# A change to a kernel

A Trainium2 kernel in raw Bass. Each change is traced through the code before it is run; then its result is given, and at the end why.

## The inputs

From the reference program:

~~~python
D_MODEL = 1024
BATCH = 1
SEQ = 1024
DEPTH = 1
DEC_BATCH = 8
DEC_SEQ = 4
PAST_LEN = 8192
PAGE_SIZE = 128
EPS = 1e-6
R_WIDTH = D_MODEL
R_HEAD = 64
R_HEADS = R_WIDTH // R_HEAD
R_DECAY_LORA = 64
R_AAA_LORA = 64
R_GATE_LORA = 128
R_COLS = 3 * R_WIDTH + R_DECAY_LORA + R_AAA_LORA + R_GATE_LORA
R_LN_EPS = 64e-5
S5_WIDTH = D_MODEL
S5_GROUP = 16
S5_GROUPS = S5_WIDTH // S5_GROUP
S5_STATE = 64
M_WIDTH = 2 * D_MODEL
M_HEAD = 64
M_HEADS = M_WIDTH // M_HEAD
M_GROUPS = 4
M_HPG = M_HEADS // M_GROUPS
M_STATE = 128
M_CONV = 4
M_CONV_DIM = M_WIDTH + 2 * M_GROUPS * M_STATE
SSD_CHUNK = 128
MEM_LEN = 256
XA_HEADS = 4
XA_HEAD_DIM = D_MODEL // XA_HEADS
D_FF = 4 * D_MODEL
N_BRANCH = 3
IN_SIZES = (N_BRANCH * D_MODEL, R_COLS, S5_WIDTH, M_WIDTH, M_CONV_DIM, M_HEADS)
IN_COLS = sum(IN_SIZES)
kernel_name = 'hybrid_rwkv7_s5_ssd_memxattn_step'
~~~

The reference program's inputs, by name, type and shape:

~~~text
x_prompt: float32 [1, 1024, 1024]
x_sample: float32 [8, 4, 1024]
cache_mem_k: float32 [1, 8, 256, 4, 256]
cache_mem_v: float32 [1, 8, 256, 4, 256]
state_rwkv: float32 [1, 8, 16, 64, 64]
state_rwkv_shift: float32 [1, 8, 3328]
state_s5_re: float32 [1, 8, 64, 64]
state_s5_im: float32 [1, 8, 64, 64]
state_conv: float32 [1, 8, 3, 3072]
state_ssm: float32 [1, 8, 32, 64, 128]
mem_prompt: float32 [1, 256, 1024]
norm_mix_pre: float32 [1, 1024]
norm_mix_post: float32 [1, 1024]
norm_xa_pre: float32 [1, 1024]
norm_xa_post: float32 [1, 1024]
norm_mlp_pre: float32 [1, 1024]
norm_mlp_post: float32 [1, 1024]
norm_mem: float32 [1, 1024]
w_in: float32 [1, 1024, 12576]
w_out: float32 [1, 1024, 1024]
rwkv_mu: float32 [1, 3328]
rwkv_w0: float32 [1, 1024]
rwkv_w2: float32 [1, 64, 1024]
rwkv_a0: float32 [1, 1024]
rwkv_a2: float32 [1, 64, 1024]
rwkv_g2: float32 [1, 128, 1024]
rwkv_k_k: float32 [1, 1024]
rwkv_k_a: float32 [1, 1024]
rwkv_r_k: float32 [1, 16, 64]
rwkv_ln_w: float32 [1, 1024]
rwkv_ln_b: float32 [1, 1024]
w_out_rwkv: float32 [1, 1024, 1024]
s5_a_re: float32 [1, 64, 64]
s5_a_im: float32 [1, 64, 64]
s5_log_dt: float32 [1, 64]
s5_b_re: float32 [1, 64, 64, 16]
s5_b_im: float32 [1, 64, 64, 16]
s5_c_re: float32 [1, 64, 16, 64]
s5_c_im: float32 [1, 64, 16, 64]
s5_d: float32 [1, 1024]
s5_w_glu: float32 [1, 1024, 1024]
w_out_s5: float32 [1, 1024, 1024]
m_conv_w: float32 [1, 4, 3072]
m_conv_b: float32 [1, 3072]
m_dt_bias: float32 [1, 32]
m_a_log: float32 [1, 32]
m_d: float32 [1, 32]
m_norm: float32 [1, 2048]
w_out_mamba: float32 [1, 2048, 1024]
xa_wq: float32 [1, 1024, 1024]
xa_wk: float32 [1, 1024, 1024]
xa_wv: float32 [1, 1024, 1024]
xa_wo: float32 [1, 1024, 1024]
mlp_w1: float32 [1, 1024, 4096]
mlp_w2: float32 [1, 4096, 1024]
~~~

## The kernel

This version passes the check below. Parts that the changes do not touch are left out, as marked.

~~~python
from contextlib import ExitStack
import concourse.bass as bass
from concourse import mybir
F32 = mybir.dt.float32
F32R = mybir.dt.float32r
I32 = mybir.dt.int32
ACT = mybir.ActivationFunctionType
ALU = mybir.AluOpType
AX = mybir.AxisListType
P = 128
D = 1024
KD = D // P
SEQ = 1024
NB = 8
TS = 4
NS = NB * TS
NT = SEQ + NS
# ... lines 18 to 21 left out
MW = 2 * D
MZ = MW // P
# ... lines 24 to 59 left out
        rows = ctx.enter_context(nc.sbuf_tensor("vec_rows", [P, 3, P], F32))
# ... lines 61 to 96 left out
def weave(*streams):
    due = [next(s, None) for s in streams]
    while any(t is not None for t in due):
        i = min((i for i, t in enumerate(due) if t is not None), key=lambda i: due[i])
        due[i] = next(streams[i], None)
# ... lines 102 to 110 left out
        S = lambda n: k.keep(f"pw_{n}")
# ... lines 112 to 122 left out
        self.first, self.last, self.pace = self.edges[part], self.edges[part + 1], pace
        return self
    def at(self, b, c=0.0):
# ... lines 126 to 166 left out
    def multiply(self, pe):
        for b in range(self.first, self.last):
            n, hi, lo = self.width(b), self.hi[:, b % 2], self.lo[:, b % 2]
            for c, (t0, m) in enumerate(chunks3()):
                e = 3 * b + c
                ps = self.banks[e % len(self.banks)]
                yield self.at(b, c)
                if c == 0:
                    pe.wait_ge(self.w_lo, b + 1)
                if e >= len(self.banks):
                    pe.wait_ge(self.off, e - len(self.banks) + 1)
                for q in range(KD):
                    for j, (w, x) in enumerate(((hi, 0), (hi, 1), (lo, 0))):
                        last = self.nc.tensor.matmul(ps[0:n, 0:m], w[:, q, 0:n], self.pair[x][:, q, t0:t0 + m],
                                                     start=q == 0 and j == 0, stop=q == KD - 1 and j == 2)
                last.then_inc(self.product, 1)
# ... lines 183 to 192 left out
def column_blocks(W, dst, func=ACT.Copy):
# ... lines 194 to 199 left out
    ts, tt, stt = nc.vector.tensor_scalar, nc.vector.tensor_tensor, nc.vector.scalar_tensor_tensor
# ... lines 201 to 221 left out
class S5Input:
    def __init__(self, k, ctx, pair, split):
        self.k, self.nc, self.pair = k, k.nc, pair
        S = lambda n: k.sem(f"s5u_{n}")
# ... lines 226 to 265 left out
    def evacuate(self, act):
        n = 0
        for s in range(2):
            for i in range(Q5 + 1):
# ... lines 270 to 272 left out
                if i < Q5:
                    if s and i == 0:
                        act.wait_ge(self.stored, 16)
                    dst = self.out[:, :].rearrange("p (g t c) -> p g t c", t=Q5, c=GC)[:, :, i, :]
# ... lines 277 to 283 left out
    def tensor(self, pe):
        n = 0
        for s in range(2):
            for i in range(Q5 + 1):
                yield self.at(s, i)
                rows = P if i < Q5 else NS
                at = slice(i, SEQ, Q5) if i < Q5 else slice(SEQ, NT)
                if n >= 6:
                    pe.wait_ge(self.off, n - 5)
                for q in range(KD):
                    if i == 0:
                        pe.wait_ge(self.w_lo, 8 * s + q + 1)
                    for j, (w, x) in enumerate(((self.hi, 0), (self.hi, 1), (self.lo, 0))):
                        last = self.nc.tensor.matmul(self.banks[n % 6][0:rows, :], self.pair[x][:, q, at], w[q],
                                                     start=q == 0 and j == 0, stop=q == KD - 1 and j == 2)
                    if i == Q5 and s == 0 and q < KD - 1:
                        last.then_inc(self.freed, 1)
                last.then_inc(self.product, 1)
                n += 1
class S5Params:
    def __init__(self, k, v, ctx):
        self.k, self.v, self.nc = k, v, k.nc
        S = lambda n: k.sem(f"s5p_{n}")
        self.rows_in, self.b_in, self.c_in, self.stated, self.d_in = S("rows_in"), S("b_in"), S("c_in"), S("states_in"), S("d_in")
        self.turned, self.turned_off, self.reduced, self.sines, self.spread = S("turned"), S("turned_off"), S("reduced"), S("sines"), S("spread")
        def sb(name, shape):
            return ctx.enter_context(k.nc.sbuf_tensor(f"s5p_{name}", shape, F32))
        self.rows, self.dtr = sb("rows", [PAIRS, 3, P]), sb("dt_rows", [PAIRS, 2])
# ... lines 312 to 314 left out
    def sync(self, sp):
# ... lines 316 to 322 left out
        for i, n in enumerate(("s5_c_re", "s5_c_im")):
            src = w[n][0].rearrange("(a g) c p -> (g c) a p", g=8)
            for half in range(2):
                sp.dma_start(self.cr[:, i, :, 64 * half:64 * half + 64], src).then_inc(self.c_in, 16)
        for i, n in enumerate(("s5_b_re", "s5_b_im")):
            src = w[n][0].rearrange("(q h) p c -> h p q c", h=2)
# ... lines 329 to 365 left out
        tt, ts = nc.vector.tensor_tensor, nc.vector.tensor_scalar
# ... lines 367 to 470 left out
        self.k, self.v, self.nc, self.at = k, v, k.nc, at
        S = lambda n: k.sem(f"s5w_{n}")
# ... lines 473 to 475 left out
        k, v, tt = self.k, self.v, self.nc.vector.tensor_tensor
# ... lines 477 to 511 left out
        k, v, nc, bank = self.k, self.v, self.nc, self.k.bank[5]
# ... lines 513 to 535 left out
        v, bank, activation = self.v, self.k.bank[5], self.nc.scalar.activation
# ... lines 537 to 560 left out
class S5Scan:
    def __init__(self, k, v, at):
        self.k, self.v, self.nc, self.at = k, v, k.nc, at
        S = lambda n: k.sem(f"s5s_{n}")
# ... lines 565 to 568 left out
        self.t_turned, self.t_off, self.squared, self.cubed, self.gate, self.gated, self.stored = (
            S(n) for n in ("t_turned", "t_off", "squared", "cubed", "gate", "gated", "stored"))
        self.out_turned, self.out_off, self.out = S("out_turned"), S("out_off"), S("out")
    def sync(self, sp):
        k, v = self.k, self.v
        for z in range(ZS):
# ... lines 575 to 581 left out
            for t in range(TS):
                src = k.us_dram[t:NS:TS, z * P:(z + 1) * P].rearrange("b (g c) -> b g c", c=GC)
# ... lines 584 to 599 left out
        k, v, nc, bank = self.k, self.v, self.nc, self.k.bank
# ... lines 601 to 687 left out
        v, bank, activation = self.v, self.k.bank, self.nc.scalar.activation
# ... lines 689 to 731 left out
    def tables(self, dve):
        v, tt = self.v, self.nc.vector.tensor_tensor
        rc, rs, pw2 = v.rc, v.rs, v.pw2
# ... lines 735 to 763 left out
        k, v, nc, tt, bank = self.k, self.v, self.nc, self.nc.vector.tensor_tensor, self.k.bank
# ... lines 765 to 837 left out
        def sb(name, shape):
            return ctx.enter_context(nc.sbuf_tensor(f"s5_{name}", shape, F32))
# ... lines 840 to 859 left out
        v.U, v.uT, v.rc, v.rs, v.G = sb("U", [P, 2, ZG * P]), sb("uT", [P, ZG, 144]), sb("rc", [P, QP, P]), sb("rs", [P, QP, P]), sb("G", [P, 2, QP, P])
        v.A, v.B, v.ta_, v.tb_ = sb("A", [P, QP, P]), sb("B", [P, QP, P]), sb("ta", [P, QP * 64]), sb("tb", [P, QP * 64])
        v.ab, v.tmp, v.ca, v.wb = sb("ab", [P, 2, QP, 8, GC]), sb("tmp", [P, QP, 9, GC]), sb("ca", [P, 2, 2, QP, 9, GC]), sb("wb", [P, 2, 2, QP, P])
        v.yr, v.pw2, v.sa, v.sb = sb("yr", [NB, TS, P]), sb("pw2", [P, 4, QP]), sb("sa", [P, NB, QP]), sb("sb", [P, NB, QP])
        period = 78.0
        at = lambda z, part: (0.65 + z + part) * period
# ... lines 866 to 965 left out
EACH = {w: sum(w in who for _, who in INVERSION) for w in "va"}
# ... lines 967 to 977 left out
        S = lambda n: k.sem(f"rp_{n}")
        self.in_, self.lw, self.w_sig, self.la, self.a_ready, self.mixed, self.k_sq, self.k_sum = (
            S("in"), S("lw"), S("w_sig"), S("la"), S("a_ready"), S("mixed"), S("k_sq"), S("k_sum"))
        self.zeroed, self.scaled, self.a_scaled = S("zeroed"), S("scaled"), S("a_scaled")
# ... lines 982 to 998 left out
        k, v, bank = self.k, self.v, self.k.bank[7]
        j, n = divmod(r, 2)
        at, T = slice(n * RW, (n + 1) * RW), v.T
# ... lines 1002 to 1025 left out
        k, v, bank, activation = self.k, self.v, self.k.bank[7], self.nc.scalar.activation
# ... lines 1027 to 1062 left out
        tt, ts, stt = self.nc.vector.tensor_tensor, self.nc.vector.tensor_scalar, self.nc.vector.scalar_tensor_tensor
# ... lines 1064 to 1167 left out
        tt, copy, v = self.nc.vector.tensor_tensor, self.nc.vector.tensor_copy, self.v
# ... lines 1169 to 1228 left out
        S = lambda n: k.sem(f"rs_{n}")
# ... lines 1230 to 1322 left out
        S = lambda n: k.sem(f"rf_{n}")
        self.summed, self.centred, self.squared, self.varsum, self.logged, self.rstd, self.gate, self.gated, self.stored = (
            S("summed"), S("centred"), S("squared"), S("varsum"), S("logged"), S("rstd"), S("gate"), S("gated"), [S("stored0"), S("stored1")])
    def tensor(self, pe, r, slot, bon_off, y_off):
        if not 0 <= r < ROUNDS:
            return
        k, v, bank = self.k, self.v, self.k.bank[7]
        j, n = divmod(r, 2)
        if slot == 15:
            pe.wait_ge(bon_off, min(ROUNDS, r + 4))
            if r:
                pe.wait_ge(self.gated, r)
            pe.wait_ge(y_off, r + 1)
            heads(self.nc.tensor.matmul, bank, v.centre, v.y[:, r % 2, :], start=True, stop=True).then_inc(self.summed, 1)
        elif slot == 19:
            pe.wait_ge(self.centred, r + 1)
            pe.wait_ge(self.squared, r + 1)
            heads(self.nc.tensor.matmul, bank, v.ones, v.F[0], start=True, stop=True).then_inc(self.varsum, 1)
        elif slot == 23:
            pe.wait_ge(self.logged, r + 1)
            self.nc.tensor.matmul(bank[:, :], v.g2[:, j * P:(j + 1) * P], v.lora[:, 1, n * RW:(n + 1) * RW], start=True, stop=True).then_inc(self.gate, 1)
# ... lines 1344 to 1346 left out
        k, v, bank = self.k, self.v, self.k.bank[7]
        tt, ts, stt = self.nc.vector.tensor_tensor, self.nc.vector.tensor_scalar, self.nc.vector.scalar_tensor_tensor
# ... lines 1349 to 1419 left out
    def __init__(self, W, x, kind, dst, gate=None, prev=None, after=None):
        self.W, self.x, self.kind, self.dst, self.gate, self.prev, self.after = W, x, kind, dst, gate, prev, after
class Sums:
    def __init__(self, k, ctx, tag, pair, inputs, jobs, banks, pace, columns):
        self.k, self.nc, self.pair, self.inputs, self.jobs, self.banks, self.pace, self.columns = k, k.nc, pair, inputs, jobs, banks, pace, columns
        self.base = len(columns.blocks)
        S = lambda n: k.sem(f"{tag}_{n}")
# ... lines 1427 to 1433 left out
        def sb(name, shape, dtype):
            return ctx.enter_context(k.nc.sbuf_tensor(f"{tag}_{name}", shape, dtype))
# ... lines 1436 to 1443 left out
    def at(self, b, c=0.0):
# ... lines 1445 to 1461 left out
        for i, (src, after) in enumerate(self.inputs):
# ... lines 1463 to 1540 left out
    def multiply(self, pe):
        n = len(self.banks)
        for b, j in enumerate(self.jobs):
            for c, (t0, m) in enumerate(chunks3()):
                e = 3 * b + c
                yield self.at(b, c)
                if c == 0 and b:
                    pe.wait_ge(self.w_lo, b)
                if e == 0:
                    pe.wait_ge(self.early_lo, 1)
                elif b == self.first[j.x]:
                    pe.wait_ge(self.x_lo, 3 * j.x + c + 1)
                if e >= n:
                    pe.wait_ge(self.off[e % n], e // n)
                for q in range(KD):
                    if e == 0 and q == 4:
                        pe.wait_ge(self.x_lo, 1)
                    for i, (w, x) in enumerate(((self.hi, 0), (self.hi, 1), (self.lo, 0))):
                        last = self.nc.tensor.matmul(self.banks[e % n][:, 0:m], w[:, self.slot(b), q, :], self.pair[x][:, q, t0:t0 + m],
                                                     start=q == 0 and i == 0, stop=q == KD - 1 and i == 2)
                last.then_inc(self.product, 1)
# ... lines 1562 to 1576 left out
        tt, n, sig = self.nc.vector.tensor_tensor, len(self.banks), 0
# ... lines 1578 to 1606 left out
        S = lambda n: k.sem(f"rx_{n}")
# ... lines 1608 to 1611 left out
        (self.v_in, self.s_in, self.vk_made, self.sa_made, self.vk_used, self.y_made, self.y_out, self.s_out, self.back) = (
            S(n) for n in ("v_in", "s_in", "vk_made", "sa_made", "vk_used", "y_made", "y_out", "s_out", "back"))
        (self.y_turned, self.y_here, self.summed, self.centred, self.squared, self.varsum, self.rstd, self.gate, self.gated, self.out) = (
            S(n) for n in ("y_turned", "y_here", "summed", "centred", "squared", "varsum", "rstd", "gate", "gated", "out"))
# ... lines 1616 to 1664 left out
        k, v, nc, bank = self.k, self.v, self.nc, self.k.bank
# ... lines 1666 to 1754 left out
        k, nc, T, W, bank = self.k, self.nc, self.T, RP * NS, self.k.bank
        tt, ts = nc.vector.tensor_tensor, nc.vector.tensor_scalar
# ... lines 1757 to 1879 left out
        S = lambda n: k.sem(f"tail_{n}")
        self.in_, self.turned, self.copied, self.out = S("in"), S("turned"), S("copied"), S("out")
        self.tile = region[:, 12288:12288 + (RT + MX) * TAIL].rearrange("p (b t) -> p b t", t=TAIL)
        self.rows = region[0:TAIL, 8600:8600 + R_COLS]
# ... lines 1884 to 1905 left out
    def tensor(self, pe, mixed):
        for i, (a, n) in enumerate(self.groups):
            yield self.at(i)
            if i == 0:
                pe.wait_ge(self.in_, 32)
            if i == 1:
                pe.wait_ge(mixed, 1)
            if i >= 2:
                pe.wait_ge(self.copied, i - 1)
            for q in range(n):
                last = self.nc.tensor.transpose(self.k.bank[(3, 0)[i % 2]][0:TAIL, q * P:(q + 1) * P], self.tile[:, a + q, :], self.k.ident[:, :])
            last.then_inc(self.turned, 1)
# ... lines 1918 to 1925 left out
def branch_sums(k, v, columns):
# ... lines 1927 to 1935 left out
    with ExitStack() as ctx:
        pair = Pair(k, ctx, "sum_x")
        region = ctx.enter_context(nc.sbuf_tensor("sum_region", [P, 14144], F32))
# ... lines 1939 to 1941 left out
        samples = RwkvSamples(k, v, region, sums.spare, sums.x_lo, tails)
# ... lines 1943 to 1959 left out
def rwkv(k, v):
    nc = k.nc
    with ExitStack() as ctx:
        def sb(name, shape):
            return ctx.enter_context(nc.sbuf_tensor(f"r_{name}", shape, F32))
# ... lines 1965 to 2007 left out
CH = SEQ // P
class MambaSteps:
    def __init__(self, k, m):
        self.k, self.m, self.nc = k, m, k.nc
        S = lambda n: k.sem(f"mdt_{n}")
# ... lines 2013 to 2015 left out
    def sync(self, sp):
# ... lines 2017 to 2023 left out
        sp.dma_start(k.acum_dram, m.acum).then_inc(self.acum_out, 16)
    def pool(self, pool):
        m = self.m
        yield 2
# ... lines 2028 to 2039 stand in the diff
        k, m, nc = self.k, self.m, self.nc
        tt = nc.vector.tensor_tensor
        t0, t1, ac, asm = m.t0, m.t1, m.acum[:, 0:SEQ].rearrange("h (c t) -> h c t", t=P), m.acum[:, SEQ:NT].rearrange("h (b t) -> h b t", t=TS)
# ... lines 2043 to 2055 left out
        dve.drain().then_inc(self.summed, 1)
# ... lines 2057 to 2078 left out
        tt(m.diag[:, :, :], k.ident[0:32, 0:32].unsqueeze(1).broadcast_to([32, CH, 32]), m.endT[:, 0:8].unsqueeze(2).broadcast_to([32, CH, 32]), ALU.mult)
        dve.drain().then_inc(self.weighed, 1)
        yield 40
# ... lines 2082 to 2088 stand in the diff
        nc.vector.tensor_copy(m.grow_s[:, :, :], k.bank[5][:, :].rearrange("p (a t) -> p a t", t=NS))
        dve.drain().then_inc(self.off, 1)
    def scalar(self, act):
# ... lines 2092 to 2097 left out
        act.wait_ge(self.summed, 1)
# ... lines 2099 to 2111 left out
    def tensor(self, pe):
        k, m, nc = self.k, self.m, self.nc
        yield 28
        pe.wait_ge(self.weighed, 1)
        pe.wait_ge(self.endd, 1)
# ... lines 2117 to 2123 stand in the diff
            f = m.feats[:, a * P:(a + 1) * P]
            nc.tensor.matmul(k.bank[4][:, a:a + 1], f, m.hv[:, 2:3], start=True, stop=True)
            nc.tensor.matmul(k.bank[4][:, MZ + a * NB:MZ + (a + 1) * NB], f, m.endT[:, 8:16], start=True, stop=True)
            last = nc.tensor.matmul(k.bank[5][:, a * NS:(a + 1) * NS], f, m.grow[:, :], start=True, stop=True)
            if a % 4 == 3 and a < MZ - 1:
# ... lines 2129 to 2135 stand in the diff
        (self.conv_in, self.tail_in, self.z_in, self.ab_in, self.conv_turned, self.convd, self.silud, self.rows_turned, self.rows_off, self.segd, self.expd,
         self.mixed, self.diag_done) = (S(n) for n in ("conv_in", "tail_in", "z_in", "ab_in", "conv_turned", "convd", "silud", "rows_turned", "rows_off", "segd",
# ... lines 2138 to 2144 stand in the diff
        return self.LOOP + self.EACH * b
    def last(self):
        return self.loop(NB)
    def tail(self):
        return self.last() - 12
    def sync(self, sp):
# ... lines 2151 to 2153 left out
        sp.dma_start(m.tail[:, :, :], k.proj[R_COLS + MW:ROWS, SEQ:NT].rearrange("(a p) t -> p a t", p=P)).then_inc(self.tail_in, 16)
        sp.dma_start(m.zs[:, :, :], k.proj[R_COLS:R_COLS + MW, SEQ:NT].rearrange("(a p) t -> p a t", p=P)).then_inc(self.z_in, 16)
        for b in range(NB):
            s = b % 2
# ... lines 2158 to 2164 stand in the diff
                yield self.loop(b - 1) + 4
                sp.wait_ge(self.h_out[s], 16 * (b // 2))
            sp.dma_start(m.hb[:, s, :, :], self.state[b].rearrange("(a p) n -> p a n", p=P)).then_inc(self.h_in[s], 16)
            if b >= 1:
                yield self.loop(b) + 0.5
                sp.wait_ge(self.upd_off, 4 * b)
                sp.dma_start(self.out[b - 1].rearrange("(a p) n -> p a n", p=P), m.hb[:, 1 - s, :, :]).then_inc(self.h_out[1 - s], 16)
        yield self.last()
        sp.wait_ge(self.upd_off, 4 * NB)
        sp.dma_start(self.out[NB - 1].rearrange("(a p) n -> p a n", p=P), m.hb[:, 1, :, :]).then_inc(self.h_out[1], 16)
        yield self.tail() + 20
        sp.wait_ge(self.normed, 1)
        sp.dma_start(k.ym_dram[:, :, SEQ:NT], m.ys[:, :, :]).then_inc(self.y_out, 16)
# ... lines 2178 to 2180 left out
        sp.wait_ge(self.y_out, 16)
    def tensor(self, pe):
        k, m, nc, f = self.k, self.m, self.nc, self.FIRST
        cv, bank = m.cv, k.bank
        yield f
        pe.wait_ge(self.steps.off, 1)
        pe.wait_ge(self.conv_in, 16)
        for a in range(MX):
            last = nc.tensor.transpose(bank[a // 12][:, (a % 12) * 24:(a % 12) * 24 + 24], m.crow[:, a * P:(a + 1) * P], k.ident[0:24, 0:24])
# ... lines 2190 to 2206 stand in the diff
                yield self.loop(b) + 1.5 * g
                n = 4 * b + g
                if g == 0:
                    pe.wait_ge(self.h_in[b % 2], 16 * (b // 2 + 1))
                if n >= 2:
                    pe.wait_ge(self.h_off, n - 1)
                for q in range(4):
# ... lines 2214 to 2237 stand in the diff
        for q in range(4):
            last = nc.tensor.matmul(bank[2][:, 0:4 * NS], k.ones[:, :], sq[:, :, q, :], start=q == 0, stop=q == 3)
        last.then_inc(self.summed, 1)
    def scalar(self, act):
        k, m, f, activation = self.k, self.m, self.FIRST, self.nc.scalar.activation
        yield f + 20
        act.wait_ge(self.convd, 1)
        activation(m.cv[:, :, :], m.tmp[:, :, :], ACT.Silu).then_inc(self.silud, 1)
        act.wait_ge(self.z_in, 16)
        activation(m.zs[:, :, :], m.zs[:, :, :], ACT.Silu).then_inc(self.zsil, 1)
# ... lines 2248 to 2253 stand in the diff
                act.wait_ge(self.h_turned, 4 * b + g + 1)
# ... lines 2255 to 2260 stand in the diff
        yield self.tail() + 12
        self.nc.scalar.preload_act_table_set("natural_log_exp_and_others")
        act.wait_ge(self.summed, 1)
        activation(m.rs[:, :], k.bank[2][:, 0:4 * NS], ACT.Ln, bias=k.eps[:, 0:1], scale=1.0 / 512)
        act.drain()
        activation(m.rs[:, :], m.rs[:, :], ACT.Exp, scale=-0.5).then_inc(self.rstd, 1)
    def vector(self, dve):
        k, m, nc, f = self.k, self.m, self.nc, self.FIRST
        tt, cw, pad, bank = nc.vector.tensor_tensor, k.col["m_conv_w"], m.pad, k.bank
        c4, t4 = [x[:, :, :].rearrange("p a (b t) -> p a b t", t=TS) for x in (m.cv, m.tmp)]
# ... lines 2271 to 2276 stand in the diff
        dve.wait_ge(self.conv_turned, 1)
# ... lines 2278 to 2294 left out
        last.then_inc(self.convd, 1)
# ... lines 2296 to 2327 stand in the diff
                for q in range(4):
                    a = 4 * g + q
                    last = nc.vector.scalar_tensor_tensor(out=m.hb[:, b % 2, a, :], in0=m.hb[:, b % 2, a, :], scalar=m.end_s[:, a, b:b + 1],
                                                          in1=bank[4 + g % 2][:, q * P:(q + 1) * P], op0=ALU.mult, op1=ALU.add)
                last.then_inc(self.upd_off, 1)
    def finish_vector(self, dve):
        k, m, nc, bank = self.k, self.m, self.nc, self.k.bank
# ... lines 2335 to 2350 stand in the diff
        tt(ys, ys, m.zs[:, :, :], ALU.mult).then_inc(self.gated, 1)
        yield self.tail() + 9
        dve.wait_ge(self.squared, 1)
# ... lines 2354 to 2356 left out
        dve.wait_ge(self.rstd, 1)
# ... lines 2358 to 2360 left out
        last.then_inc(self.normed, 1)
def mamba_first(k, m, columns):
    nc = k.nc
    with ExitStack() as ctx:
        def sb(name, shape):
            return ctx.enter_context(nc.sbuf_tensor(f"m1_{name}", shape, F32))
        m.hv, m.endT, m.diag = sb("head_vecs", [32, 4]), sb("endT", [32, 16]), sb("diag", [32, CH, 32])
        shared = sb("shared", [P, 7 * NT])
        m.dtT, m.t0, m.t1, m.reset, m.wT, m.dt, m.acum = [shared[0:32, i * NT:(i + 1) * NT] for i in range(7)]
# ... lines 2370 to 2376 stand in the diff
        columns.begin(1, samples.last() / (columns.edges[2] - columns.edges[1]))
# ... lines 2378 to 2386 stand in the diff
                weave(columns.settled(sp), columns.load(sp), columns.store(sp), steps.sync(sp), samples.sync(sp))
            @block.gpsimd
            def _(pool):
                weave(steps.pool(pool))
            @block.tensor
            def _(pe):
                weave(columns.multiply(pe), steps.tensor(pe), samples.tensor(pe))
            @block.scalar
            def _(act):
                weave(columns.high(act), columns.evacuate(act), steps.scalar(act), samples.scalar(act))
            @block.vector
            def _(dve):
                weave(columns.low(dve), steps.vector(dve), samples.vector(dve), samples.finish_vector(dve))
    release(k)
class MambaGroups:
# ... lines 2402 to 2406 left out
        S = lambda n: k.sem(f"mg_{n}")
        two = lambda n: [S(f"{n}{s}") for s in range(2)]
        self.raw_in, self.ab_in, self.z_in = two("raw_in"), two("ab_in"), two("z_in")
        (self.zeroed, self.convd, self.silud, self.turned, self.rows_off, self.bt_off, self.grown, self.segd, self.expd, self.cgrown, self.mixed) = (
            S(n) for n in ("zeroed", "convd", "silud", "turned", "rows_off", "bt_off", "grown", "segd", "expd", "cgrown", "mixed"))
        (self.y_done, self.y_off, self.st_done, self.h_done, self.h_turned, self.h_copied, self.h_stored) = (
            S(n) for n in ("y_done", "y_off", "st_done", "h_done", "h_turned", "h_copied", "h_stored"))
# ... lines 2414 to 2423 left out
    def load_raw(self, sp):
        for ci in range(24):
# ... lines 2426 to 2428 left out
            if ci == 0:
                sp.wait_ge(self.zeroed, 1)
# ... lines 2431 to 2433 left out
            sp.dma_start(self.m.raw[:, s, 3:3 + SEQ], self.k.proj[r:r + P, 0:SEQ]).then_inc(self.raw_in[s], 16)
    def load_decays(self, sp):
        for n in range(self.N):
            g, c = divmod(n, CH)
            yield self.at(n, -1.7)
            if n >= 2:
                sp.wait_ge(self.y_done, n - 1)
            sp.dma_start(self.m.seg[:, n % 2, :, :], self.k.acum_dram[GH * g:GH * g + GH, c * P:(c + 1) * P].partition_broadcast(P)).then_inc(self.ab_in[n % 2], 16)
    def move_z(self, sp):
        for z in range(16):
            g, q = divmod(z, 4)
            yield self.at(8 * g + 8, 0.4 * q - 0.8)
            if z >= 2:
                sp.wait_ge(self.summed, z - 1)
# ... lines 2448 to 2463 left out
    def rows_tensor(self, pe):
        k, m, nc = self.k, self.m, self.nc
        for n in range(self.N):
            g, c = divmod(n, CH)
            cv, t = m.cv[:, g % 2], slice(c * P, (c + 1) * P)
# ... lines 2469 to 2520 left out
    def conv_vector(self, dve):
        k, m = self.k, self.m
        cw, cb = k.col["m_conv_w"], k.col["m_conv_b"]
# ... lines 2524 to 2654 left out
    def norm_scalar(self, act):
        k, m, activation = self.k, self.m, self.nc.scalar.activation
        for g in range(4):
# ... lines 2658 to 2672 left out
            activation(m.rstd[:, :], m.rstd[:, :], ACT.Exp, scale=-0.5).then_inc(self.rstd_ready, 1)
    def grow_pool(self, pool):
        m = self.m
        for n in range(self.N):
# ... lines 2677 to 2682 left out
            pool.tensor_tensor(o, o, m.cv[:, g % 2, 5, c * P:(c + 1) * P].unsqueeze(1).broadcast_to([P, GH, P]), ALU.mult).then_inc(self.cgrown, 1)
def mamba_second(k, m, columns):
    nc = k.nc
    with ExitStack() as ctx:
        def sb(name, shape):
            return ctx.enter_context(nc.sbuf_tensor(f"m2_{name}", shape, F32))
# ... lines 2689 to 2713 left out
def project_and_mamba(k, pair, split):
# ... lines 2715 to 2720 left out
    columns = Columns(k, pair, parts, [k.w["w_out_mamba"][0][0:D, b * P:(b + 1) * P] for b in range(2)], split, k.bank[6:8])
    project_and_s5(k, pair, columns)
# ... lines 2723 to 2729 stand in the diff
    return columns
class BackTimes:
    CHUNKS = ((768, 288), (0, 384), (384, 384))
# ... lines 2733 to 2743 left out
class BackProducts:
# ... lines 2745 to 2776 left out
    def low(self, dve):
        for hu, u, hf, b, raw in self.halves():
            yield self.times.half(hu - 3) + 0.3
            dve.wait_ge(self.w_hi, hu + 1)
            self.nc.vector.tensor_tensor(self.lo[:, hu % 4, :, :], raw, self.hi[:, hu % 4, :, :], ALU.subtract).then_inc(self.w_lo, 1)
    def multiply(self, pe, ready):
        for hu, u, hf, b, raw in self.halves():
            yield self.times.half(hu)
            kk = u // 8
            t0, m = self.times.CHUNKS[kk % 3]
            if b == 0:
                for sem, n in ready[kk][hf]:
                    pe.wait_ge(sem, n)
            pe.wait_ge(self.w_lo, hu + 1)
            if hf == 0 and u >= 2:
                pe.wait_ge(self.off[u % 2], u // 2)
            ps = self.bank(u)[:, 0:m]
            for q in range(4):
                for i, (w, x) in enumerate(((self.hi, 0), (self.hi, 1), (self.lo, 0))):
                    last = self.nc.tensor.matmul(ps, w[:, hu % 4, q, :], self.pair[x][:, 4 * hf + q, t0:t0 + m],
                                                 start=hf == 0 and q == 0 and i == 0, stop=hf == 1 and q == 3 and i == 2)
            last.then_inc(self.product if hf else self.used, 1)
class BackGate:
# ... lines 2800 to 2864 left out
    def high(self, act):
        for p in range(3):
            for h in range(2):
# ... lines 2868 to 2870 left out
                src = self.work[p % 2][:, 4 * h:4 * h + 4, 0:self.times.CHUNKS[p][1]]
                self.nc.scalar.activation(self.part(0, p, h), src, ACT.Copy).then_inc(self.g_hi, 1)
    def low(self, dve):
        for p in range(3):
            for h in range(2):
                yield self.times.off(8 * p + 7) + 3.5 + 2 * h
                dve.wait_ge(self.g_hi, 2 * p + h + 1)
                src = self.work[p % 2][:, 4 * h:4 * h + 4, 0:self.times.CHUNKS[p][1]]
                self.nc.vector.tensor_tensor(self.part(1, p, h), src, self.part(0, p, h), ALU.subtract).then_inc(self.g_lo, 1)
class BackNorms:
    def __init__(self, k, ctx, products, gains):
# ... lines 2882 to 2886 left out
        self.rstd = ctx.enter_context(k.nc.sbuf_tensor("bn_rstd", [P, 384], F32))
# ... lines 2888 to 2949 left out
    def tensor(self, pe):
        for i, s, kk, t, m, end in self.items():
            for b in range(8):
                yield self.times.half(2 * (8 * kk + b) + 3) + 0.1
                pe.wait_ge(self.squared, 8 * i + b + 1)
                if b == 0 and i:
                    pe.wait_ge(self.rstd1, i)
                self.nc.tensor.matmul(self.k.bank[5][:, 0:m], self.k.ones[:, :], self.sq[:, b % 2, 0:m], start=b == 0, stop=b == 7).then_inc(self.summed, 1)
# ... lines 2958 to 3108 left out
class SampleAttention:
# ... lines 3110 to 3138 left out
    def pool(self, pool):
        w = self.k.w
        for j in range(64):
# ... lines 3142 to 3151 left out
            src = w["cache_mem_k" if j < 32 else "cache_mem_v"][0][b, a * P:(a + 1) * P, 2 * pair:2 * pair + 2, :].rearrange("p h d -> p (h d)")
# ... lines 3153 to 3257 left out
class BackMlp:
# ... lines 3259 to 3337 left out
    def multiply(self, pe):
        for v in self.visits:
            for i, (c, n, at) in enumerate(v.chunks):
                t0, m = self.times.CHUNKS[c]
                yield at
                if i == 0:
                    pe.wait_ge(self.w_lo, v.hv + v.halves)
                if v.down:
                    pe.wait_ge(self.h_lo, self.hidden_at[v.e, c])
                elif v.e == 0:
                    pe.wait_ge(self.norms.n_lo, 4 * (4 + c))
                if n >= 4:
                    pe.wait_ge(self.off, n - 3)
                ps, x = self.k.bank[n % 4][:, 0:m], self.hidden if v.down else self.pair
                for q in range(4 * v.halves):
                    s = (v.hv + q // 4) % 4
                    for j, (w, h) in enumerate(((self.pr.hi, 0), (self.pr.hi, 1), (self.pr.lo, 0))):
                        last = self.nc.tensor.matmul(ps, w[:, s, q % 4, :], x[h][:, q, t0:t0 + m], start=q == 0 and j == 0, stop=q == 4 * v.halves - 1 and j == 2)
                last.then_inc(self.product, 1)
# ... lines 3357 to 3420 left out
    def root(self, act):
        activation, rstd = self.nc.scalar.activation, self.norms.rstd
# ... lines 3423 to 3438 left out
    def make(self, dve):
        gain, rstd = self.k.col["norm_mlp_post"], self.norms.rstd
# ... lines 3441 to 3475 left out
    def store(self, sp):
        y, ys = self.k.out["y_prompt"][0], self.k.out["y_sample"].rearrange("b t d -> (b t) d")
# ... lines 3478 to 3486 left out
def back(k, pair):
    nc, w = k.nc, k.w
    with ExitStack() as ctx:
        def sb(name, shape):
            return ctx.enter_context(nc.sbuf_tensor(f"b_{name}", shape, F32))
# ... lines 3492 to 3495 left out
        with nc.sbuf_tensor("b_region", [P, 11940], F32) as region, nc.sbuf_tensor("b_work", [P, 3, KD, 384], F32) as shared:
# ... lines 3497 to 3502 left out
        samples = SampleAttention(k, products, work, region, norms)
# ... lines 3504 to 3542 left out
        def sb(name, shape):
            return ctx.enter_context(k.nc.sbuf_tensor(f"ft_{name}", shape, F32))
# ... lines 3545 to 3563 left out
    def tensor(self, pe):
        transpose, bank = self.nc.tensor.transpose, self.k.bank
        for j in range(8):
            yield self.at(j)
            pe.wait_ge(self.in_[j % 4], 16 * (j // 4 + 1))
            for g in range(2):
                if j:
                    pe.wait_ge(self.off[g], j)
                for q in range(4):
                    last = transpose(bank[g][:, q * P:(q + 1) * P], self.rows[:, j % 4, (4 * g + q) * P:(4 * g + q + 1) * P], self.k.ident[:, :])
                last.then_inc(self.turned, 1)
        yield self.at(8)
        pe.wait_ge(self.s_in, 16)
        pe.wait_ge(self.off[0], 8)
        for q in range(KD):
            last = transpose(bank[0][:, q * NS:(q + 1) * NS], self.srow[:, q * P:(q + 1) * P], self.k.ident[0:NS, 0:NS])
        last.then_inc(self.turned, 1)
# ... lines 3581 to 3648 left out
class FrontMemory:
# ... lines 3650 to 3656 left out
        def sb(name, shape):
            return ctx.enter_context(k.nc.sbuf_tensor(f"fm_{name}", shape, F32))
# ... lines 3659 to 3664 left out
    def sync(self, sp):
# ... lines 3666 to 3675 left out
        dst = [o[name][0, 0].rearrange("(a p) h d -> p a (h d)", p=P) for name in ("mem_k_prompt", "mem_v_prompt")]
# ... lines 3677 to 3810 left out
def build(nc, ins, outs):
# ... lines 3812 to 3814 left out
    with ExitStack() as ctx:
        def sb(name, shape):
            return ctx.enter_context(nc.sbuf_tensor(name, shape, F32))
# ... lines 3818 to 3838 left out
        k.acum_dram = nc.dram_tensor("acum_scratch", [32, NT], F32).ap()
# ... lines 3840 to 3883 left out
~~~

## The check

Each version is built for the chip and then run in the instruction-level simulator with its race detector on. The run must end, and the outputs must be finite and agree with the reference within bounds. A version can fail by a data race, a semaphore race, a deadlock, NaN or inf, wrong values, a read of memory that it has not written, or a refusal by the build. The simulator fills memory that was never written with NaN and refuses most reads of bytes that still belong to an earlier tile.

## Change 1, to the kernel above

~~~diff
--- before.py
+++ after.py
@@ -2028,12 +2028,14 @@
         pool.wait_ge(self.masks, 1)
         for first, pattern, base, mult in ((True, [[-TS, NB], [0, TS]], 0, 1), (False, [[TS, NB], [0, TS]], TS - 1, -1),
                                            (False, [[TS, NB], [1, TS]], 0, -1)):
-            v = m.causal[:, :].rearrange("s (b t) -> s b t", t=TS)
-            pool.affine_select(out=v, in_=v, compare_op=ALU.is_ge, fill=0.0, base=base, pattern=pattern, channel_multiplier=mult)
+            for g in range(4):
+                v = m.causal[g * NS:(g + 1) * NS, :].rearrange("s (b t) -> s b t", t=TS)
+                pool.affine_select(out=v, in_=v, compare_op=ALU.is_ge, fill=0.0, base=base, pattern=pattern, channel_multiplier=mult)
             pool.drain()
         for pattern, base, mult in (([[-TS, NB]], 0, 1), ([[TS, NB]], TS - 1, -1)):
-            pool.affine_select(out=m.mine[:, :], in_=m.mine[:, :], compare_op=ALU.is_ge, fill=0.0, base=base, pattern=pattern,
-                               channel_multiplier=mult)
+            for g in range(4):
+                v = m.mine[g * NS:(g + 1) * NS, :]
+                pool.affine_select(out=v, in_=v, compare_op=ALU.is_ge, fill=0.0, base=base, pattern=pattern, channel_multiplier=mult)
             pool.drain()
         pool.engine_nop().then_inc(self.made, 1)
     def vector(self, dve):
@@ -2082,7 +2084,9 @@
         dve.wait_ge(self.turned, 1)
         for i, dst in enumerate((m.dt_t, m.acum_t, m.w_t)):
             nc.vector.tensor_copy(dst[:, 0:CH, :], k.bank[i][:, 0:256].rearrange("p (c h) -> p c h", c=CH))
-            nc.vector.tensor_copy(dst[0:NS, CH, :], k.bank[i][0:NS, 256:288])
+            for g in range(4):
+                rows = slice(g * NS, (g + 1) * NS)
+                nc.vector.tensor_copy(m.own_s[rows, i, :], k.bank[i][rows, 256 + 8 * g:264 + 8 * g])
         nc.vector.tensor_copy(m.end[:, :, :], k.bank[3][:, 0:256].rearrange("p (c h) -> p c h", c=CH))
         nc.vector.tensor_copy(m.d[:, :], k.bank[4][:, 0:MZ])
         nc.vector.tensor_copy(m.end_s[:, :, :], k.bank[4][:, MZ:MZ + P].rearrange("p (a b) -> p a b", b=NB))
@@ -2117,7 +2121,8 @@
         for i, src in enumerate((m.dt, m.acum, m.wT)):
             for c in range(CH):
                 nc.tensor.transpose(k.bank[i][:, c * 32:(c + 1) * 32], src[:, c * P:(c + 1) * P], k.ident[0:32, 0:32])
-            nc.tensor.transpose(k.bank[i][0:NS, 256:288], src[:, SEQ:NT], k.ident[0:32, 0:32])
+            for g in range(4):
+                nc.tensor.matmul(k.bank[i][g * NS:(g + 1) * NS, 256:288], src[:, SEQ:NT], k.ident[0:32, 0:32], start=True, stop=True)
             yield 30 + 2 * i
         nc.tensor.matmul(k.bank[3][:, 0:256], k.ones[0:32, :], m.diag[:, :, :].rearrange("h c e -> h (c e)"), start=True, stop=True)
         for a in range(MZ):
@@ -2129,7 +2134,7 @@
                 yield 36 + a / 4
         last.then_inc(self.turned, 1)
 class MambaSamples:
-    FIRST, LOOP, EACH = 42, 96, 24
+    FIRST, LOOP, EACH, DIAG = 42, 96, 20, (0, 5, 4, 1)
     def __init__(self, k, m, steps):
         self.k, self.m, self.nc, self.steps = k, m, k.nc, steps
         S = lambda n: k.sem(f"ms_{n}")
@@ -2138,7 +2143,8 @@
                                                        "expd", "mixed", "diag_done"))
         self.h_in, self.h_out = [S(f"h_in{s}") for s in range(2)], [S(f"h_out{s}") for s in range(2)]
         (self.h_turned, self.h_off, self.y_done, self.upd, self.upd_off, self.b_made, self.zsil, self.gated, self.squared, self.summed, self.rstd, self.normed,
-         self.y_out) = (S(n) for n in ("h_turned", "h_off", "y_done", "upd", "upd_off", "b_made", "zsil", "gated", "squared", "summed", "rstd", "normed", "y_out"))
+         self.y_out, self.zeroed, self.spread, self.y_here, self.y_turned, self.diag_off) = (S(n) for n in ("h_turned", "h_off", "y_done", "upd", "upd_off", "b_made", "zsil", "gated", "squared", "summed", "rstd", "normed", "y_out",
+                                             "zeroed", "spread", "y_here", "y_turned", "diag_off"))
         self.state = k.w["state_ssm"][0].rearrange("b h p n -> b (h p) n")
         self.out = k.out["ssm_sample"][0].rearrange("b h p n -> b (h p) n")
     def loop(self, b):
@@ -2158,7 +2164,8 @@
             if b == 0:
                 yield self.FIRST - 10
                 sp.wait_ge(self.steps.acum_out, 16)
-                sp.dma_start(m.seg[:, :, :], k.acum_dram[:, SEQ:NT].partition_broadcast(NS)).then_inc(self.ab_in, 16)
+                for g in range(4):
+                    sp.dma_start(m.seg[g * NS:(g + 1) * NS, :, :], k.acum_dram[8 * g:8 * g + 8, SEQ:NT].partition_broadcast(NS)).then_inc(self.ab_in, 16)
                 yield self.FIRST + 1
                 sp.wait_ge(self.steps.off, 1)
             elif b >= 2:
@@ -2190,17 +2197,20 @@
         last.then_inc(self.conv_turned, 1)
         yield f + 22
         pe.wait_ge(self.silud, 1)
-        for a in range(20):
-            nc.tensor.transpose(bank[a // 4][0:NS, (a % 4) * P:(a % 4 + 1) * P], cv[:, a, :], k.ident[:, :])
         for g in range(4):
-            last = nc.tensor.matmul(bank[5][0:NS, g * NS:(g + 1) * NS], cv[:, 16 + g, :], cv[:, 20 + g, :], start=True, stop=True)
+            rows = slice(g * NS, (g + 1) * NS)
+            for q in range(4):
+                nc.tensor.matmul(bank[0][rows, q * P:(q + 1) * P], cv[:, 4 * g + q, :], k.ident[:, :], start=True, stop=True)
+            nc.tensor.matmul(bank[1][rows, 0:P], cv[:, 16 + g, :], k.ident[:, :], start=True, stop=True)
+            last = nc.tensor.matmul(bank[1][rows, P:P + NS], cv[:, 16 + g, :], cv[:, 20 + g, :], start=True, stop=True)
         last.then_inc(self.rows_turned, 1)
         yield f + 46
         pe.wait_ge(self.mixed, 1)
-        for h in range(32):
-            at = 64 * (h % 2)
-            last = nc.tensor.matmul(bank[0][at:at + 64, (h // 2) * NS:(h // 2 + 1) * NS], m.xd[:, h * 64:(h + 1) * 64], m.seg[:, h, :],
-                                    start=True, stop=True)
+        for j in range(8):
+            for g in range(4):
+                at, rows = 64 * (j % 2), slice(g * NS, (g + 1) * NS)
+                last = nc.tensor.matmul(bank[self.DIAG[g]][at:at + 64, (j // 2) * NS:(j // 2 + 1) * NS], m.xd[rows, j * 64:(j + 1) * 64], m.seg[rows, j, :],
+                                        start=True, stop=True)
         last.then_inc(self.diag_done, 1)
         for b in range(NB):
             for g in range(4):
@@ -2214,24 +2224,32 @@
                     last = nc.tensor.transpose(bank[2 + g % 2][:, q * P:(q + 1) * P], m.hb[:, b % 2, 4 * g + q, :], k.ident[:, :])
                 last.then_inc(self.h_turned, 1)
             for g in range(4):
-                yield self.loop(b) + 9 + g
+                yield self.loop(b) + 2.5 + 1.5 * g
                 pe.wait_ge(self.h_off, 4 * b + g + 1)
-                for a in range(4 * g, 4 * g + 4):
-                    last = nc.tensor.matmul(bank[1][:, a * NS + TS * b:a * NS + TS * b + TS], m.hT[:, a, :], cv[:, 20 + a // 4, TS * b:TS * b + TS],
-                                            start=True, stop=True)
+                if b == 0 and g == 0:
+                    pe.wait_ge(self.spread, 1)
+                    pe.wait_ge(self.diag_off, 1)
+                last = nc.tensor.matmul(bank[1][g * NS:(g + 1) * NS, :], m.cz[:, g, 32 * b:32 * b + 32], m.hT[:, 4 * g:4 * g + 4, :].rearrange("n q p -> n (q p)"),
+                                        start=b == 0, stop=b == NB - 1)
             last.then_inc(self.y_done, 1)
-            for g in range(4):
-                yield self.loop(b) + 14 + 2.5 * g
-                n = 4 * b + g
-                if g == 0:
+            for i in range(2):
+                yield self.loop(b) + 12 + 4 * i
+                n = 2 * b + i
+                if i == 0:
                     pe.wait_ge(self.b_made, b + 1)
-                if n >= 2:
-                    pe.wait_ge(self.upd_off, n - 1)
+                if n:
+                    pe.wait_ge(self.upd_off, 2 * n)
                 for q in range(4):
-                    a = 4 * g + q
-                    last = nc.tensor.matmul(bank[4 + g % 2][:, q * P:(q + 1) * P], m.xw[:, a * P:(a + 1) * P], m.btb[:, b % 2, g * P:(g + 1) * P],
-                                            start=True, stop=True)
+                    for g in (2 * i, 2 * i + 1):
+                        rows = slice(g * NS, (g + 1) * NS)
+                        last = nc.tensor.matmul(bank[4 + g % 2][:, q * P:(q + 1) * P], m.xw[rows, q * P:(q + 1) * P], m.btb[rows, b % 2, :],
+                                                start=True, stop=True)
                 last.then_inc(self.upd, 1)
+        yield self.tail() + 0.8
+        pe.wait_ge(self.y_here, 1)
+        for q in range(4):
+            last = nc.tensor.transpose(bank[3][:, q * P:(q + 1) * P], m.yt[:, q * P:(q + 1) * P], k.ident[:, :])
+        last.then_inc(self.y_turned, 1)
         yield self.tail() + 10
         pe.wait_ge(self.squared, 1)
         sq = m.tmp[:, 0:MZ, :].rearrange("p (g q) t -> p g q t", q=4)
@@ -2248,6 +2266,11 @@
         yield f + 36
         act.wait_ge(self.segd, 1)
         activation(m.seg[:, :, :], m.seg[:, :, :], ACT.Exp).then_inc(self.expd, 1)
+        yield f + 48
+        act.wait_ge(self.diag_done, 1)
+        for g in range(4):
+            last = activation(m.yd[:, 4 * g:4 * g + 4, :], k.bank[self.DIAG[g]][:, 0:4 * NS].rearrange("p (q t) -> p q t", q=4), ACT.Copy)
+        last.then_inc(self.diag_off, 1)
         for b in range(NB):
             for g in range(4):
                 yield self.loop(b) + 1.5 * g + 2
@@ -2255,6 +2278,9 @@
                 if b >= 1:
                     act.wait_ge(self.y_done, b)
                 activation(m.hT[:, 4 * g:4 * g + 4, :], k.bank[2 + g % 2][:, :].rearrange("p (q n) -> p q n", q=4), ACT.Copy).then_inc(self.h_off, 1)
+        yield self.tail()
+        act.wait_ge(self.y_done, NB)
+        activation(m.yt[:, :], k.bank[1][:, :], ACT.Copy).then_inc(self.y_here, 1)
         yield self.tail() + 8
         act.wait_ge(self.gated, 1)
         activation(m.tmp[:, 0:MZ, :], m.ys[:, :, :], ACT.Square).then_inc(self.squared, 1)
@@ -2271,6 +2297,7 @@
         def tap(j):
             return pad[:, :, :, j:j + TS], cw[:, j * MX:(j + 1) * MX].unsqueeze(2).unsqueeze(3).broadcast_to([P, MX, NB, TS])
         yield 8
+        nc.vector.memset(m.cz[:, :, :], 0.0).then_inc(self.zeroed, 1)
         dve.wait_ge(self.tail_in, 16)
         nc.vector.tensor_copy(pad[:, :, :, 3:7], m.tail[:, :, :].rearrange("p a (b t) -> p a b t", t=TS))
         yield f + 8
@@ -2296,32 +2323,33 @@
         yield f + 28
         dve.wait_ge(self.rows_turned, 1)
         dve.wait_ge(self.steps.made, 1)
-        tt(m.cb[:, :, :], bank[5][0:NS, 0:4 * NS].rearrange("s (g l) -> s g l", g=4), m.causal[:, :].unsqueeze(1).broadcast_to([NS, 4, NS]), ALU.mult)
-        dve.wait_ge(self.ab_in, 16)
-        tt(m.seg[:, :, :], m.seg[:, :, :], m.acum_t[0:NS, CH, :].unsqueeze(2).broadcast_to([NS, 32, NS]), ALU.subtract)
+        tt(m.cb[:, :], bank[1][:, P:P + NS], m.causal[:, :], ALU.mult)
+        dve.wait_ge(self.ab_in, 64)
+        tt(m.seg[:, :, :], m.seg[:, :, :], m.own_s[:, 1, :].unsqueeze(2).broadcast_to([P, 8, NS]), ALU.subtract)
         yield f + 30
         dve.drain()
         nc.vector.tensor_scalar(m.seg[:, :, :], m.seg[:, :, :], 0.0, None, ALU.min).then_inc(self.segd, 1)
-        for q in range(4):
-            yield f + 31 + q
-            v = bank[q][0:NS, :].rearrange("s (h p) -> s h p", p=64)
-            for dst, by in ((m.xd, m.dt_t), (m.xw, m.w_t)):
-                tt(dst[:, q * 512:(q + 1) * 512].rearrange("s (h p) -> s h p", p=64), v,
-                   by[0:NS, CH, 8 * q:8 * q + 8].unsqueeze(2).broadcast_to([NS, 8, 64]), ALU.mult)
-        nc.vector.tensor_copy(m.bt[:, :], bank[4][0:NS, :])
+        yield f + 31
+        for i, dst in ((0, m.xd), (2, m.xw)):
+            tt(dst.rearrange("s (h p) -> s h p", p=64), bank[0][:, :].rearrange("s (h p) -> s h p", p=64), m.own_s[:, i, :].unsqueeze(2).broadcast_to([P, 8, 64]), ALU.mult)
+        nc.vector.tensor_copy(m.bt[:, :], bank[1][:, 0:P])
+        yield f + 36
+        dve.wait_ge(self.zeroed, 1)
+        c = m.cv[:, 20:24, :].rearrange("n g (b t) -> n g b t", t=TS)
+        nc.vector.tensor_copy(m.cz[:, :, 0:252].rearrange("n g (b r) -> n g b r", r=36)[:, :, :, 0:TS], c[:, :, 0:NB - 1, :])
+        nc.vector.tensor_copy(m.cz[:, :, 252:256], c[:, :, NB - 1, :]).then_inc(self.spread, 1)
         yield f + 40
         dve.wait_ge(self.expd, 1)
-        for g in range(4):
-            tt(m.seg[:, 8 * g:8 * g + 8, :], m.seg[:, 8 * g:8 * g + 8, :], m.cb[:, g, :].unsqueeze(1).broadcast_to([NS, 8, NS]), ALU.mult)
+        tt(m.seg[:, :, :], m.seg[:, :, :], m.cb[:, :].unsqueeze(1).broadcast_to([P, 8, NS]), ALU.mult)
         dve.drain().then_inc(self.mixed, 1)
         for b in range(NB):
             yield self.loop(b) + 3
             if b >= 2:
-                dve.wait_ge(self.upd, 4 * (b - 1))
+                dve.wait_ge(self.upd, 2 * (b - 1))
             nc.vector.tensor_scalar(m.btb[:, b % 2, :], m.bt[:, :], m.mine[:, b:b + 1], None, ALU.mult).then_inc(self.b_made, 1)
             for g in range(4):
-                yield self.loop(b) + 16.5 + 2.5 * g
-                dve.wait_ge(self.upd, 4 * b + g + 1)
+                yield self.loop(b) + 14 + 2 * g
+                dve.wait_ge(self.upd, 2 * b + g // 2 + 1)
                 if g == 0:
                     dve.wait_ge(self.h_in[b % 2], 16 * (b // 2 + 1))
                     dve.wait_ge(self.h_turned, 4 * b + 4)
@@ -2335,16 +2363,16 @@
         tt = nc.vector.tensor_tensor
         ys, tmp = m.ys[:, :, :], m.tmp[:, 0:MZ, :]
         yield self.tail() + 1
-        dve.wait_ge(self.diag_done, 1)
-        dve.wait_ge(self.y_done, NB)
-        tt(ys, bank[1][:, :].rearrange("p (a t) -> p a t", t=NS), m.grow_s[:, :, :], ALU.mult)
+        dve.wait_ge(self.diag_off, 1)
+        dve.wait_ge(self.y_turned, 1)
+        tt(ys.rearrange("p (g q) t -> p g q t", q=4), bank[3][:, :].rearrange("p (q g t) -> p g q t", q=4, g=4), m.grow_s[:, :, :].rearrange("p (g q) t -> p g q t", q=4), ALU.mult)
         tt(tmp, m.cv[:, 0:MZ, :], m.d[:, :].unsqueeze(2).broadcast_to([P, MZ, NS]), ALU.mult)
         yield self.tail() + 2
         dve.drain()
         tt(ys, ys, tmp, ALU.add)
         yield self.tail() + 3
         dve.drain()
-        tt(ys, ys, bank[0][:, :].rearrange("p (a t) -> p a t", t=NS), ALU.add)
+        tt(ys, ys, m.yd[:, :, :], ALU.add)
         yield self.tail() + 4
         dve.wait_ge(self.zsil, 1)
         dve.drain()
@@ -2370,7 +2398,7 @@
         m.hb = shared[:, 0:2 * MW].rearrange("p (s a n) -> p s a n", s=2, n=P)
         m.hT = shared[:, 2 * MW:3 * MW].rearrange("p (a n) -> p a n", n=P)
         m.feats, m.grow = sb("feats", [32, MW])[:, :], sb("grow", [32, NS])
-        m.causal, m.mine, m.end_s, m.grow_s = sb("causal", [NS, NS]), sb("mine", [NS, NB]), sb("end_s", [P, MZ, NB]), sb("grow_s", [P, MZ, NS])
+        m.causal, m.mine, m.end_s, m.grow_s = sb("causal", [P, NS]), sb("mine", [P, NB]), sb("end_s", [P, MZ, NB]), sb("grow_s", [P, MZ, NS])
         m.zs, m.ys = sb("zs", [P, MZ, NS]), sb("ys", [P, MZ, NS])
         steps = MambaSteps(k, m)
         samples = MambaSamples(k, m, steps)
@@ -2378,9 +2406,10 @@
         m.tail, m.cv, m.tmp = [columns.spare[:, i * MX * NS:(i + 1) * MX * NS].rearrange("p (a t) -> p a t", t=NS) for i in range(3)]
         m.pad = columns.spare[:, 3 * MX * NS:3 * MX * NS + MX * NB * 7].rearrange("p (a b j) -> p a b j", a=MX, b=NB)
         m.crow = sb("crow", [3 * NB, XBC])[:, :]
-        xs = sb("xs", [NS, 2, MW])
+        xs = sb("xs", [P, 2, 512])
+        m.own_s, m.cz, m.yt, m.yd = sb("own_s", [P, 3, 8]), sb("cz", [P, 4, 256]), sb("yt", [P, 512]), sb("yd", [P, MZ, NS])
         m.xd, m.xw = xs[:, 0, :], xs[:, 1, :]
-        m.bt, m.btb, m.seg, m.cb, m.rs = sb("bt", [NS, 512]), sb("btb", [NS, 2, 512]), sb("seg", [NS, 32, NS]), sb("cb", [NS, 4, NS]), sb("rs", [P, 4 * NS])
+        m.bt, m.btb, m.seg, m.cb, m.rs = sb("bt", [P, P]), sb("btb", [P, 2, P]), sb("seg", [P, 8, NS]), sb("cb", [P, NS]), sb("rs", [P, 4 * NS])
         with nc.Block() as block:
             @block.sync
             def _(sp):
@@ -2723,7 +2752,7 @@
     with ExitStack() as ctx:
         def sb(name, shape):
             return ctx.enter_context(nc.sbuf_tensor(f"m_{name}", shape, F32))
-        m.dt_t, m.acum_t, m.w_t = sb("dt_t", [P, CH + 1, 32]), sb("acum_t", [P, CH + 1, 32]), sb("w_t", [P, CH + 1, 32])
+        m.dt_t, m.acum_t, m.w_t = sb("dt_t", [P, CH, 32]), sb("acum_t", [P, CH, 32]), sb("w_t", [P, CH, 32])
         m.end, m.d = sb("end", [P, CH, 32]), sb("d", [P, MZ])
         mamba_first(k, m, columns)
         mamba_second(k, m, columns)
~~~

### Trace

1. The diff, in order:
- Pool: `causal` and `mine` masks are made per 32-row quadrant.
- Steps vector: `own_s[rows, i, :]` replaces slot CH of `dt_t`, `acum_t`, `w_t`. Steps tensor: four identity matmuls per bank 0 to 2, columns 256:288.
- `EACH` goes from 24 to 20; `DIAG` and semaphores `zeroed, spread, y_here, y_turned, diag_off` are new.
- Sync: four `seg` loads, `ab_in` reaching 64.
- Samples tensor: rows in banks 0 and 1, diagonal products in banks 0, 5, 4, 1, y accumulated in bank 1 over b, updates in two pairs, then transposes into bank 3.
- Scalar: copies to `yd` and `yt`. Vector: `cz` clear and spread, new `upd` counts. `finish_vector`: waits `diag_off`, `y_turned`, reads bank 3 and `yd`.
- Shapes: `xs`, `bt`, `btb`, `seg`, `cb`, `causal`, `mine` on 128 partitions; `own_s`, `cz`, `yt`, `yd` new.

2. Masks and own rows. Each slice starts at partition 0, 32, 64 or 96, so the pattern repeats per quadrant. For g=3 the matmul puts all 32 heads of the 32 tokens at partitions 96:128, and the copy takes columns 280:288, which are heads 24 to 31. `turned` stands between. The initial mask fill is in lines left out. Space shrinks: `xs` alone falls from 16384 to 4096 bytes per partition, against about 8 KiB of new tensors.

3. `seg` load. Does the wait cover four DMAs? Four increments of 16 give 64, and `dve.wait_ge(self.ab_in, 64)` needs all of them. Group g receives heads 8g to 8g+7, matching `own_s[:, 1, :]`. Closed.

4. Banks 0 and 1. Group g writes x blocks 4g to 4g+3 to bank 0, and B plus CB to bank 1, columns 0:160. All are read by Vector before `mixed`, and PE waits on `mixed` before the diagonal products. Those use K=32 row tiles, one bank per row tile: 0, 5, 4, 1. The Trainium skill's PSUM page says two row tiles must not write one bank at once; here the banks are distinct. Head 8g+j lands in block 4g+j//2, half j%2, as `yd` expects.

5. `cz`. C of token 4b+t belongs at column 32b + 4b + t = 36b + t. For b=0 to 6 the 252 columns split by 36 give this; b=7 gives 252:256. `zeroed` orders the clear, and `spread` is waited before the first y matmul.

6. Y accumulation. Does `start=b == 0` for g=1 clear g=0's partial sum? Output rows are 32g to 32g+31, and the same page gives the cleared zone as the bank times the quadrants written. Four groups sit in four quadrants, so none clears another. The act reads of bank 1's diagonal end before `diag_off`, which PE waits on at b=0, g=0. `hT` is rewritten only after `y_done` reaches b. Closed.

7. Updates. For i=0, g=0 uses bank 4 and g=1 bank 5; for i=1, g=2 and g=3 use the same. PE waits `upd_off` ≥ 2n, n = 2b+i. At b=0, i=1 that is 2, which Vector's g=0 and g=1 supply. At b=3, i=0 it is 12, the total of three samples. At b=7, i=0 it is 28; at b=7, i=1 it is 30. Vector waits `upd` ≥ 2b + g//2 + 1: at b=7, 15, 15, 16, 16. Within one sample these alternate without a cycle. `btb` reuse waits `upd` ≥ 2(b-1), correct.

8. Program order at the tail. `loop(7)` = 96 + 140 = 236, `last()` = 256, `tail()` = 244. PE's sample stream is one generator. After b=7's y products (238.5 to 243) it yields 248, emits pair i=0, yields 252, emits `wait_ge(upd_off, 30)` and pair i=1. Only then does it reach `yield self.tail() + 0.8`. That value, 244.8, is smaller, but a generator cannot go back: the transposes that increment `y_turned` stand behind the wait for 30 in PE's queue.

9. Does Vector get to `upd_off` 30 without `y_turned`? On Vector, `samples.vector(dve)` and `samples.finish_vector(dve)` are separate streams in one `weave`, which picks the least due time. For b=7, the sample stream runs its `btb` step at 239 and then is due at `loop(7) + 14` = 250 for g=0, 252 for g=1. `finish_vector` is due at `self.tail() + 1` = 245, so it is picked first. It emits `dve.wait_ge(self.diag_off, 1)` and `dve.wait_ge(self.y_turned, 1)` ahead of every b=7 update.

10. The values there. Before b=7's updates, `upd_off` is 28, from b=0 to 6 (the last at `loop(6) + 20` = 236). PE issues y(7), pair i=0 with 28 satisfied, then stops at 30. Vector stops at `y_turned` ≥ 1 with `upd_off` still 28. Raising it to 29 and 30 needs Vector instructions placed after that wait. `y_turned` has one increment, behind PE's wait.

11. Can another stream free it? `y_here` comes from act at 244 after `y_done` = 8, which PE gives at 243, so `yt` is made, but PE cannot reach its transposes. Only the Vector sample updates increment `upd_off`. The previous code waited on `y_done` at that place, an increment that preceded the last updates in PE's stream. That no longer holds for `y_turned`.

12. Ranking. The diagonal, accumulation and update arithmetic close. The cycle of steps 8 to 10 is fixed by emission order and holds on every schedule: PE waits for 30 updates, Vector waits for the turned y. The forecast is a run that halts near the end of the first Mamba block.

Verdict before the run: it deadlocks (chance of passing: 3 in 100).

### Result

The version deadlocked.

~~~text
DeadlockException: Deadlock detected!
simulate(): machine quiescent with 45 timeline(s) still parked — deadlock:
  core 0 I-10754: parked on SemWait { wait: SyncWait { sync_type: semaphore, id: 145, ant_name: Some("ms_upd_off"), wait_mode: sem_ge_imm, wait_value: Some(30), wait_reg: None }, receive_overhead_ns: 29 }
  core 0 I-11054: parked on SemWait { wait: SyncWait { sync_type: semaphore, id: 148, ant_name: Some("ms_gated"), wait_mode: sem_ge_imm, wait_value: Some(1), wait_reg: None }, receive_overhead_ns: 8 }
[cut]
~~~

## Trying a fix

Steps 8 to 10 found this cycle: `ms_upd_off` parked at 30 is PE's wait before pair i=1 of b=7, with `y_turned` queued behind it; `ms_gated` at 1 is act's tail wait, starved by Vector's earlier wait. The repair issues the transposes before the b=7 pairs.

~~~diff
--- before.py
+++ after.py
@@ -2233,4 +2233,10 @@
                                         start=b == 0, stop=b == NB - 1)
             last.then_inc(self.y_done, 1)
+            if b == NB - 1:
+                yield self.tail() + 0.8
+                pe.wait_ge(self.y_here, 1)
+                for q in range(4):
+                    last = nc.tensor.transpose(bank[3][:, q * P:(q + 1) * P], m.yt[:, q * P:(q + 1) * P], k.ident[:, :])
+                last.then_inc(self.y_turned, 1)
             for i in range(2):
                 yield self.loop(b) + 12 + 4 * i
@@ -2246,9 +2252,4 @@
                                                 start=True, stop=True)
                 last.then_inc(self.upd, 1)
-        yield self.tail() + 0.8
-        pe.wait_ge(self.y_here, 1)
-        for q in range(4):
-            last = nc.tensor.transpose(bank[3][:, q * P:(q + 1) * P], m.yt[:, q * P:(q + 1) * P], k.ident[:, :])
-        last.then_inc(self.y_turned, 1)
         yield self.tail() + 10
         pe.wait_ge(self.squared, 1)
~~~

`y_turned` now needs only `y_here`, which follows `y_done` 8, so Vector passes its wait at 245 and emits updates g=0 and g=1 at 250 and 252, giving 30. Bank 3 is free, because PE has waited for `h_off` 32 by then. The `rstd` wait comes after 253, behind both updates, so it closes no new cycle. The remaining risk is a fault in the regrouped layout or bank use that the halt hid. Chance of passing: 83 in 100.

The patched version passed the check.

The patched version passed the check, which confirms the cycle that the try names; it was not run on a chip. The patch cures the fault and keeps the whole change. It gives up letting the b=7 update pairs run ahead of `y_here`. Starting `finish_vector` after the last update at 256 would likely also break the cycle; its first steps would then no longer overlap those updates.

## Why change 1 failed

The deciding rule comes from the code: `weave` chooses between streams by due time but keeps the order inside one generator, and each engine stops at an unmet wait in its emitted order. Before the change, `finish_vector` waited on `y_done`, which PE raised ahead of the last sample's updates. A chip would hang too (not run); the Trainium skill's page on debugging hangs lists unsatisfiable semaphore waits as a cause.

The trace in hindsight. The forecast was right, by the real cause, and steps 8 to 10 decided it. Step 2 left the initial mask fill to omitted lines. The patched version's pass supports, for the simulator only, the closures on masks, `seg` loads, `cz`, the accumulation in bank 1 and the diagonal banks, since the patch leaves those lines unchanged. No second fault showed.

To carry over. When a change to woven streams adds a handshake between two engines, write out each engine's emitted order near the new wait. A due time smaller than an earlier one in the same generator does not move the instruction forward, while a separate stream on the other engine can overtake.
